# A change to a kernel

A Trainium2 kernel in raw Bass. Each change is traced through the code before it is run; then its result is given, and at the end why.

## The inputs

From the reference program:

~~~python
D_MODEL = 1024
BATCH = 1
SEQ = 256
DEPTH = 1
DEC_BATCH = 8
DEC_SEQ = 8
PAST_LEN = 2048
PAGE_SIZE = 128
MIX_WIDTH = D_MODEL
ATTN_WIDTH = MIX_WIDTH // 2
CONV_CH = MIX_WIDTH - ATTN_WIDTH
N_HEADS = 8
HEAD_DIM = ATTN_WIDTH // N_HEADS
MOBA_BLOCK = 256
MOBA_TOPK = 3
Q_CHUNK = 32
CONV_K = 31
GN_GROUPS = 8
D_FF = ((8 * D_MODEL // 3 + 255) // 256) * 256
DEEPNORM_ALPHA = (2.0 * DEPTH) ** 0.25
DEEPNORM_BETA = (8.0 * DEPTH) ** -0.25
LN_EPS = 1e-5
NEG_INF = -1e30
kernel_name = 'hymba_moba_conformer_macaron_decoder_step'
_drawn_inputs = setup_inputs
def setup_inputs(seed: int = 0) -> dict:
    key = jax.random.key(seed)
    ks = jax.random.split(key, 32)
    n_pages = PAST_LEN // PAGE_SIZE
    n_pool = (DEC_BATCH * n_pages * 5) // 4
    f32 = jnp.float32
    def nrm(k, shape, s):
        return jax.random.normal(k, shape, f32) * s
    w_in = nrm(ks[8], (DEPTH, D_MODEL, 3 * ATTN_WIDTH + 2 * CONV_CH), D_MODEL ** -0.5)
    w_in = w_in.at[:, :, 2 * ATTN_WIDTH:3 * ATTN_WIDTH].multiply(DEEPNORM_BETA)
    page_table = jax.random.permutation(ks[5], n_pool)[:DEC_BATCH * n_pages].reshape(DEC_BATCH, n_pages).astype(jnp.int32)
    return {
        'x_prompt': nrm(ks[0], (BATCH, SEQ, D_MODEL), 1.0),
        'x_sample': nrm(ks[1], (DEC_BATCH, DEC_SEQ, D_MODEL), 1.0),
        'cache_k': nrm(ks[2], (DEPTH, n_pool, N_HEADS, PAGE_SIZE, HEAD_DIM), 1.0),
        'cache_v': nrm(ks[3], (DEPTH, n_pool, N_HEADS, PAGE_SIZE, HEAD_DIM), 1.0),
        'state_conv': nrm(ks[4], (DEPTH, DEC_BATCH, CONV_K - 1, CONV_CH), 1.0),
        'page_table': page_table,
        'c_prompt': nrm(ks[6], (BATCH, D_MODEL), 1.0),
        'c_sample': nrm(ks[7], (DEC_BATCH, D_MODEL), 1.0),
        'w_ada': nrm(ks[9], (DEPTH, D_MODEL, 9 * D_MODEL), D_MODEL ** -0.5),
        'b_ada': nrm(ks[10], (DEPTH, 9 * D_MODEL), 0.02),
        'ffn1_wg': nrm(ks[11], (DEPTH, D_MODEL, D_FF), D_MODEL ** -0.5),
        'ffn1_wu': nrm(ks[12], (DEPTH, D_MODEL, D_FF), D_MODEL ** -0.5),
        'ffn1_wd': nrm(ks[13], (DEPTH, D_FF, D_MODEL), D_FF ** -0.5 * DEEPNORM_BETA),
        'w_in': w_in,
        'w_dw': nrm(ks[14], (DEPTH, CONV_K, CONV_CH), CONV_K ** -0.5),
        'b_dw': nrm(ks[15], (DEPTH, CONV_CH), 0.02),
        'gn_g': 1.0 + nrm(ks[16], (DEPTH, CONV_CH), 0.05),
        'gn_b': nrm(ks[17], (DEPTH, CONV_CH), 0.02),
        'beta_attn': 1.0 + nrm(ks[18], (DEPTH, ATTN_WIDTH), 0.05),
        'beta_conv': 1.0 + nrm(ks[19], (DEPTH, CONV_CH), 0.05),
        'w_out': nrm(ks[20], (DEPTH, MIX_WIDTH, D_MODEL), MIX_WIDTH ** -0.5 * DEEPNORM_BETA),
        'ffn2_wg': nrm(ks[21], (DEPTH, D_MODEL, D_FF), D_MODEL ** -0.5),
        'ffn2_wu': nrm(ks[22], (DEPTH, D_MODEL, D_FF), D_MODEL ** -0.5),
        'ffn2_wd': nrm(ks[23], (DEPTH, D_FF, D_MODEL), D_FF ** -0.5 * DEEPNORM_BETA),
        'ln_g': 1.0 + nrm(ks[24], (DEPTH, 3, D_MODEL), 0.05),
        'ln_b': nrm(ks[25], (DEPTH, 3, D_MODEL), 0.02),
    }
def setup_inputs(seed=0):
    import zlib
    import numpy as np
    out = dict(_drawn_inputs(seed))
    spreads = {}
    factors = {'b_dw': 8.0, 'gn_g': 7.606, 'gn_b': 22.089, 'beta_attn': 64.0, 'beta_conv': 8.0}
    for name, (base, spread) in spreads.items():
        noise = np.random.default_rng([zlib.crc32(name.encode()), seed]).standard_normal(out[name].shape)
        drawn = base * np.exp(spread * noise) if base else spread * noise
        out[name] = __import__('jax').numpy.asarray(drawn.astype(out[name].dtype))
    for name, factor in factors.items():
        out[name] = (out[name] * factor).astype(out[name].dtype)
    return out
~~~

## The kernel

This version passes the check below. Parts that the changes do not touch are left out, as marked.

~~~python
from contextlib import ExitStack
import numpy as np
import concourse.bass as bass
from concourse import mybir
F32 = mybir.dt.float32
F32R = mybir.dt.float32r
I32 = mybir.dt.int32
U32 = mybir.dt.uint32
ALU = mybir.AluOpType
ACT = mybir.ActivationFunctionType
AX = mybir.AxisListType.X
P = 128
D = 1024
NCH = D // P
SEQ = 256
DB, DT = 8, 8
NS = DB * DT
T = SEQ + NS
NH, HD = 8, 64
AW = NH * HD
NHP = AW // P
CC = 512
NCC = CC // P
TAPS = 31
ST = TAPS - 1
PAST, PAGE, BLK = 2048, 128, 256
NPG = PAST // PAGE
NBLK = PAST // BLK
# ... lines 29 to 35 left out
RING = 4
UMAX = NF // 2 * UC
CB = ST + SEQ + DB * (ST + DT)
SB = ST + DT
QPITCH = P + DT
QB = 64 + P + DT + NHP * 2 * QPITCH
C_ID, C_LN, C_GN, C_REL, C_SEL = 0, P, 2 * P, 3 * P, 6 * P
C_POS = C_SEL + 16
C_OWN = C_POS + P
C_IOTA = C_OWN + 120
C_RC = C_IOTA + 8
C_M = C_RC + 8
# ... lines 48 to 54 stand in the diff
    c[:, C_ID:C_ID + P] = np.eye(P)
    c[:, C_LN:C_LN + P] = 1.0 / D
    c[:, C_GN:C_GN + P] = (p[:, None] // 64 == p[None, :] // 64) / 64.0
    for at, q0, keys in ((0, 0, P), (P, P, 2 * P)):
        rel = np.arange(keys)[None, :] - (q0 + p[:, None])
        c[:, C_REL + at:C_REL + at + keys] = np.where(rel <= 0, rel, -3e34)
    for r in range(18):
# ... lines 62 to 64 left out
    m = 2.0 ** (-(h + 1.0))
    key = np.arange(120) - 56
    ok = (key[None, :] >= 0) & (key[None, :] <= t[:, None]) & (r[:, None] == 0)
    c[:, C_OWN:C_OWN + 120] = np.where(ok, m[:, None] * (key[None, :] - t[:, None]), NEG)
    c[:, C_IOTA:C_IOTA + 8] = np.arange(8)[None, :]
    c[:, C_RC:C_RC + 8] = m[:, None] * (BLK * np.arange(8)[None, :] - PAST + (r - t)[:, None])
    c[:, C_M] = m
# ... lines 72 to 77 stand in the diff
WIN_ORDER = [8, 9, 6, 7, 2, 3, 4, 5, 0, 1]
MIX_ORDER = [4, 5, 6, 7, 0, 1, 2, 3]
def raw_count(turn):
    before = KV0 // RING
    return 16 * (turn + 1) if turn < before else 16 * (turn + 1 - KVN // RING) + 64 * (KVN // RING)
def raw_count_w(phase, u, turns=0):
    return raw_count((phase[1] + u) // RING) + 16 * turns
def raw_count_kv(kvi, turns=0):
    return 16 * (KV0 // RING) + 64 * (kvi // RING + 1) + 64 * turns
def build(nc, i, o):
    es = ExitStack()
    with es:
        def sb(name, shape, dt=F32, stack=es):
            return stack.enter_context(nc.sbuf_tensor(name, shape, dt))
        def sem(name):
            return es.enter_context(nc.semaphore(name))
        bank = es.enter_context(nc.psum_tensor("bank", [P, 8, 512], F32))
        con = sb("con", [P, C_N])
        xT = sb("xT", [P, NCH, T])
        yT = sb("yT", [P, NCH, T])
        mh = sb("mh", [P, NCH, T], F32R)
        ml = sb("ml", [P, NCH, T], F32R)
        adaT = sb("adaT", [P, 72, 9])
        raw = sb("raw", [P, RING, UMAX])
# ... lines 102 to 105 left out
        dwT = sb("dwT", [P, TAPS * NCC])
# ... lines 107 to 109 left out
        tmp = sb("tmp", [P, 4, T])
        rows = tmp[:, :, :].rearrange("p a t -> p (a t)")[0:18, 0:2 * UC].rearrange("p (s c) -> p s c", s=2)
        with ExitStack() as scope:
            hh = sb("hh", [P, NF, T], F32R, scope)
            hl = sb("hl", [P, NF, T], F32R, scope)
        with ExitStack() as scope:
            xrow = sb("xrow", [P, 3, D], F32, scope)
            prow = sb("prow", [P, 4, P], F32, scope)
        with ExitStack() as scope:
            yrow = sb("yrow", [P, 3, D], F32, scope)
        with ExitStack() as scope:
            uT = sb("uT", [P, 12, T], F32, scope)
            cbuf = sb("cbuf", [P, NCC, CB], F32, scope)
            s = sb("s", [P, 2, PAST // 2 + NS], F32, scope)
            pT = sb("pT", [P, 2 * NBLK * P], F32, scope)
            po = sb("po", [NS, 2 * P], F32, scope)
            qbh = sb("qbh", [P, QB], F32R, scope)
            qbl = sb("qbl", [P, QB], F32R, scope)
            koh = sb("koh", [P, NH, NS], F32R, scope)
            kol = sb("kol", [P, NH, NS], F32R, scope)
            vtok = sb("vtok", [P, 2, AW], F32, scope)
            vsam = sb("vsam", [NS, AW], F32, scope)
            gsum = sb("gsum", [P, 2, 8], F32, scope)
            gate = sb("gate", [P, 2, 8], F32, scope)
            gmax = sb("gmax", [P, 2, 8], F32, scope)
            gidx = sb("gidx", [P, 2, 8], U32, scope)
            gidf = sb("gidf", [P, 2, 8], F32, scope)
            hit = sb("hit", [P, 2, 8, 3], F32, scope)
            ebase = sb("ebase", [P, 2, 8], F32, scope)
            bmax = sb("bmax", [P, 2, 9], F32, scope)
            nmax = sb("nmax", [P, 2], F32, scope)
# ... lines 141 to 147 stand in the diff
        khn, kln, qh, ql = (t_[:, n, 0:NHP * NS].rearrange("p (m t) -> p m t", m=NHP)
                            for t_, n in ((mh, 0), (ml, 0), (mh, 1), (ml, 1)))
        sflat = s[:, :, :].rearrange("p b c -> p (b c)")
        strow = pT[0:4 * ST, 0:2 * CC].rearrange("p (g c) -> p g c", g=2)
        ps_ = sflat[:, 0:768].rearrange("p (a c) -> p a c", a=2)
        ksam = sflat[0:NS, 768:768 + AW]
        cout = sflat[0:ST, 1280:1280 + CC]
# ... lines 155 to 160 stand in the diff
        ident = con[:, C_ID:C_ID + P]
        lnones = con[:, C_LN:C_LN + P]
        gnones = con[:, C_GN:C_GN + P]
        ld_con, ld_par, ld_x, ld_pages, ld_state = sem("ld_con"), sem("ld_par"), sem("ld_x"), sem("ld_pages"), sem("ld_state")
        raw_in = [sem(f"raw_in{k}") for k in range(RING)]
        w_hi, w_lo, w_used = sem("w_hi"), sem("w_lo"), sem("w_used")
        par_t, x_t, c_silu, c_hi, c_lo, par_ready, x_in = (sem(n) for n in ("par_t", "x_t", "c_silu", "c_hi", "c_lo", "par_ready", "x_in"))
        ada_row, ada_t, ada_out = (sem(n) for n in ("ada_row", "ada_t", "ada_out"))
        m_ready, mh_ready, ml_ready, ax_ready, y_ready = (sem(n) for n in ("m_ready", "mh_ready", "ml_ready", "ax_ready", "y_ready"))
        mean_ready, yc_ready, sq_ready, sq_used, var_ready, std_ready, xn_ready, x_ready = (
            sem(n) for n in ("mean_ready", "yc_ready", "sq_ready", "sq_used", "var_ready", "std_ready", "xn_ready", "x_ready"))
        g_ready = [sem("g_ready1"), sem("g_ready2")]
        silu_ready = [sem("silu_ready1"), sem("silu_ready2")]
        u_ready = [sem("u_ready1"), sem("u_ready2")]
        h_ready = [sem("h_ready1"), sem("h_ready2")]
        hh_ready = [sem("hh_ready1"), sem("hh_ready2")]
        hl_ready = [sem("hl_ready1"), sem("hl_ready2")]
        n_ready = sem("n_ready")
        dve_step, act_step, pool_step = sem("dve_step"), sem("act_step"), sem("pool_step")
        win_mm, sig_ready, glu_ready, u_out = (sem(n) for n in ("win_mm", "sig_ready", "glu_ready", "u_out"))
        tok_t, tok_out, st_t, st_in, gl_t, gl_out = (sem(n) for n in ("tok_t", "tok_out", "st_t", "st_in", "gl_t", "gl_out"))
        pad_ready, conv_ready = sem("pad_ready"), sem("conv_ready")
        ps_mm, ps_ready, pmax_ready, pexp, pp_ready, pp_t, pp_out, pv_mm, pv_out = (
            sem(n) for n in ("ps_mm", "ps_ready", "pmax_ready", "pexp", "pp_ready", "pp_t", "pp_out", "pv_mm", "pv_out"))
        ko_hi, ko_lo, q_zero, q_hi, q_lo = (
            sem(n) for n in ("ko_hi", "ko_lo", "q_zero", "q_hi", "q_lo"))
        qs_hi, qs_lo, gs_copy, gsum_ready, gate_mm, nmax_ready, swap_mm, rsum_mm = (
            sem(n) for n in ("qs_hi", "qs_lo", "gs_copy", "gsum_ready", "gate_mm", "nmax_ready", "swap_mm", "rsum_mm"))
# ... lines 189 to 194 stand in the diff
        stored_early = sem("stored_early")
        N_EARLY = 1 + 3 * DB + 4
        block = es.enter_context(nc.Block())
        def up_pairs(eng, body):
            body(0, 0)
            with eng.Fori(0, 4) as g:
                body(1 + 2 * g, 1)
# ... lines 202 to 205 left out
        def _(sp):
            sp.dma_start(con[:, :], i["consts"]).then_inc(ld_con, 16)
# ... lines 208 to 212 left out
            sp.dma_start(prow[0:TAPS * NCC, 2, :], i["w_dw"].rearrange("o k (r f) -> (o k r) f", f=P)).then_inc(ld_par, 16)
            sp.dma_start(prow[0:8, 3, :], i["c_prompt"].rearrange("b (r f) -> (b r) f", f=P)).then_inc(ld_par, 16)
            sp.dma_start(prow[8:72, 3, :], i["c_sample"].rearrange("b (r f) -> (b r) f", f=P)).then_inc(ld_par, 16)
            def slot_of(phase, u):
                return (phase[1] + u) % RING
            def load(phase, u, src, size, wait, turns=0):
# ... lines 219 to 221 left out
                sp.dma_start(raw[:, k, 0:size].rearrange("p (k c) -> p k c", c=UC), src).then_inc(raw_in[k], 16)
            def w_free(phase, u):
                return (w_lo, phase[0] + u - RING + 1)
            def cols(w, c):
# ... lines 226 to 229 left out
            sp.dma_start(xrow[0:NS, 2, :], i["x_sample"].rearrange("b t f -> (b t) f")).then_inc(ld_x, 16)
            sp.dma_start(pages[:, :], i["page_table"].rearrange("b n -> (b n)").unsqueeze(0)).then_inc(ld_pages, 16)
            sp.dma_start(o["conv_sample_new"][0, :, 0:ST - DT, :], i["state_conv"][0, :, DT:ST, :]).then_inc(stored, 16)
# ... lines 233 to 253 left out
            def load_pages(cache, seq, c, k, wait):
                sp.wait_ge(*wait)
                for x in range(4):
                    page = sp.value_load(pages[0:1, bass.ds(NPG * seq + 4 * c + x, 1)], min_val=0, max_val=NPOOL - 1)
                    sp.dma_start(raw[64 * (x % 2):64 * (x % 2) + 64, k % RING, 1024 * (x // 2):1024 * (x // 2) + 1024]
                                 .rearrange("p (h f) -> p h f", h=NH),
                                 cache[0][bass.ds(page, 1)].rearrange("a h (p r) d -> p (a h) (r d)", r=2)).then_inc(raw_in[k % RING], 16)
# ... lines 261 to 263 left out
            def kv_round(j, j_is_1):
                for k in range(8):
                    if k >= RING:
                        wait = (kt_ready, 16 * j + 2 * (k - RING) + 2)
                    elif j_is_1:
                        wait = (kt_ready, 2 * (k + RING) + 2)
                    else:
                        wait = (v_used, 8 * (j - 2) + k + RING + 1)
                    load_pages(i["cache_k"], 2 * j + k // 4, k % 4, k, wait)
                for k in range(8):
                    wait = (kt_ready, 16 * j + 2 * (k + RING) + 2) if k < RING else (v_used, 8 * (j - 1) + k - RING + 1)
# ... lines 275 to 292 left out
        def _(pool):
            def scale_x(n):
                pool.wait_ge(m_ready, (8, 16, 32)[n])
                pool.tensor_scalar(xT[:, :, :], xT[:, :, :], ALPHA, None, ALU.mult).then_inc(ax_ready, 1)
# ... lines 297 to 304 left out
            pool.wait_ge(glu_ready, NCC)
# ... lines 306 to 308 left out
            for c in range(NCC):
                acc = yT[:, NCC + c, :]
                sam = cbuf[:, c, ST + SEQ:CB].rearrange("p (b k) -> p b k", b=DB)
                for k in range(TAPS):
# ... lines 313 to 316 left out
                    pool.tensor_scalar(to[:, SEQ:T].rearrange("p (b t) -> p b t", b=DB), sam[:, :, k:k + DT], w, *more).then_inc(pool_step, 1)
                    steps += 1
                    if k:
                        pool.wait_ge(pool_step, steps)
                        last = k == TAPS - 1
                        pool.tensor_tensor(acc, acc, to, ALU.add).then_inc(conv_ready if last else pool_step, 1)
# ... lines 323 to 326 left out
        def _(act):
            def hi(phase, u, size=NCH * UC, more=0):
                k = (phase[1] + u) % RING
                act.wait_ge(raw_in[k], raw_count_w(phase, u) + 16 // RING * more)
                if phase[0] + u >= 2:
                    act.wait_ge(w_used, phase[0] + u - 1 + more)
                act.copy(whi[:, u % 2, 0:size], raw[:, k, 0:size]).then_inc(w_hi, 1)
# ... lines 334 to 336 left out
            act.copy(chl[:, :, 0:9].rearrange("p k r -> p r k"), cT[:, :].rearrange("p (r k) -> p r k", r=9)).then_inc(c_hi, 1)
# ... lines 338 to 345 left out
            def ada_unit(u, u_, more=0):
# ... lines 347 to 349 left out
                act.copy(rows[:, u_ % 2, :], bank[0:18, u_ % 2, 0:UC]).then_inc(ada_row, 1)
# ... lines 351 to 356 left out
            def split_m(n0):
                for n in range(NCH):
                    act.wait_ge(m_ready, n0 + n + 1)
                    act.copy(mh[:, n, :], yT[:, n, :]).then_inc(mh_ready, 1)
            def up(ffn, phase, down):
                gr, sr, hr, hhr = g_ready[ffn], silu_ready[ffn], h_ready[ffn], hh_ready[ffn]
                def body(pair, pair_):
                    more = 2 * (pair - pair_)
                    for cc in range(2):
# ... lines 366 to 371 left out
                        act.activation(tmp[:, cc, :], bank[:, cc, 0:T], ACT.Silu).then_inc(sr, 1)
# ... lines 373 to 377 left out
                    for cc in range(2):
                        act.wait_ge(hr, 2 * pair + cc + 1)
                        act.copy(hh[:, bass.ds(2 * pair + cc, 1), :].rearrange("p a t -> p (a t)"), tmp[:, 2 + cc, :]).then_inc(hhr, 1)
# ... lines 381 to 387 left out
            def norm(n):
                for q in range(4):
# ... lines 390 to 392 left out
                    act.activation(tmp[:, 2 * (q % 2):2 * (q % 2) + 2, :], yT[:, 2 * q:2 * q + 2, :], ACT.Square).then_inc(sq_ready, 1)
                act.wait_ge(var_ready, n + 1)
                act.activation(tmp[:, 0, :], bank[:, 1, 0:T], ACT.Sqrt, bias=con[:, C_EPS:C_EPS + 1]).then_inc(std_ready, 1)
                for q in range(NCH):
                    act.wait_ge(xn_ready, 4 * n + q // 2 + 1)
                    act.activation(xT[:, q, :], yT[:, q, :], ACT.Identity, scale=par1[:, 72 + 8 * n + q:73 + 8 * n + q],
                                   bias=par1[:, 96 + 8 * n + q:97 + 8 * n + q]).then_inc(x_ready, 1)
                    if n < 2 and q >= 1:
                        act.wait_ge(m_ready, 8 * (1 + 2 * n) + q)
                        act.copy(mh[:, q - 1, :], yT[:, q - 1, :]).then_inc(mh_ready, 1)
                if n < 2:
                    act.wait_ge(m_ready, 8 * (2 + 2 * n))
                    act.copy(mh[:, 7, :], yT[:, 7, :]).then_inc(mh_ready, 1)
# ... lines 406 to 409 left out
            for u, b in enumerate(WIN_ORDER):
                for cc in range(2):
# ... lines 412 to 414 left out
                    if c >= 16:
                        act.activation(yT[:, c - 16, :], src, ACT.Sigmoid).then_inc(sig_ready, 1)
                    elif c < 4:
                        act.mul(uT[:, c, :], src, HD ** -0.5).then_inc(u_out, 1)
                    elif c < 12:
                        act.copy(uT[:, c, :], src).then_inc(u_out, 1)
                if u < 8:
                    hi(WIN, u + 2)
            for g in range(2):
                act.wait_ge(st_t, g + 1)
                act.copy(cbuf[:, :, ST + SEQ + 4 * g * SB:ST + SEQ + 4 * (g + 1) * SB].rearrange("p c (b k) -> p c b k", b=4)[:, :, :, 0:ST],
                         bank[:, 4 + g, 0:480].rearrange("p (c b k) -> p c b k", c=NCC, b=4)).then_inc(st_in, 1)
            dst = [vtok[:, 0, :], vtok[:, 1, :], vsam[:, :], ktok[:, 0, :], ktok[:, 1, :], ksam]
            for n in range(6):
                act.wait_ge(tok_t, n + 1)
                w = P if n % 3 < 2 else NS
                act.copy(dst[n], bank[0:w, n % 4, :]).then_inc(tok_out, 1)
            act.wait_ge(glu_ready, NCC)
            act.copy(gsam.rearrange("p c (b t) -> p c b t", b=DB),
                     cbuf[:, :, ST + SEQ:CB].rearrange("p c (b k) -> p c b k", b=DB)[:, :, :, ST:SB]).then_inc(gs_copy, 1)
            act.wait_ge(gl_t, 1)
            act.copy(cout, bank[0:ST, 6, :]).then_inc(gl_out, 1)
            act.wait_ge(gl_t, 2)
            act.copy(csam, bank[0:NS, 7, :]).then_inc(gl_out, 1)
# ... lines 439 to 441 left out
            act.copy(qh, uT[:, 0:NHP, SEQ:T]).then_inc(qs_hi, 1)
# ... lines 443 to 448 left out
            for t_, name in ((vtok, "v_prompt_new"), (ktok, "k_prompt_new")):
                for pg in range(2):
                    act.dma_start(o[name][0, 0, pg].rearrange("h p d -> p h d"), t_[:, pg, :].rearrange("p (h d) -> p h d", h=NH)).then_inc(stored_early, 16)
            for b in range(DB):
                r = slice(DT * b, DT * b + DT)
                act.dma_start(o["v_sample_new"][0, b].rearrange("h t d -> t h d"), vsam[r, :].rearrange("t (h d) -> t h d", h=NH)).then_inc(stored_early, 16)
                act.dma_start(o["k_sample_new"][0, b].rearrange("h t d -> t h d"), ksam[r, :].rearrange("t (h d) -> t h d", h=NH)).then_inc(stored_early, 16)
                act.dma_start(o["conv_sample_new"][0, b, ST - DT:ST, :], csam[r, :]).then_inc(stored_early, 16)
            act.dma_start(o["conv_prompt_new"][0, 0], cout).then_inc(stored_early, 16)
            def prompt_exp(h):
                act.wait_ge(pmax_ready, h + 1)
                for q, (a, b) in enumerate(((0, P), (P, 3 * P))):
                    ins = act.activation(ps_[:, h % 2, a:b], ps_[:, h % 2, a:b], ACT.Exp, bias=pm[:, h % 2, q:q + 1],
                                         accum_out=pz[:, h % 2, q:q + 1])
                ins.then_inc(pexp, 1)
            def prompt_turned(h):
# ... lines 465 to 467 left out
                act.copy(ppT[:, h % 2, :], bank[:, 2 + h % 2, 0:384]).then_inc(pp_out, 1)
                if h % 2:
                    act.wait_ge(pv_mm, h + 1)
                    act.copy(yT[:, h // 2, 0:SEQ], bank[:, 4 + h // 2 % 2, 0:SEQ]).then_inc(pv_out, 1)
            for h in range(NH):
# ... lines 473 to 475 left out
            prompt_turned(NH - 1)
            def q_high(j, b2, first=False):
                if first:
                    act.wait_ge(qs_hi, 1)
                elif b2:
                    act.wait_ge(own_ready, 2 * j + 1)
                else:
                    act.wait_ge(own_ready, 2 * j)
                for r in range(2):
                    for e in range(2):
                        at = 64 * r + QPITCH * e
                        ins = act.copy(qbh[64 * r:64 * r + 64, at:at + NHP * 2 * QPITCH].rearrange("p (m c) -> p m c", m=NHP)[:, :, 0:DT],
# ... lines 488 to 493 stand in the diff
                        act.wait_ge(kt_ready, 16 * j + 2 * k + hf + 1)
                        if hf == 0 and not (first and k < 2):
                            act.wait_ge(k_used, 8 * j + k - 1)
                        act.copy(kh[:, k % 2, 2 * hf:2 * hf + 2, :], bank[:, 2 * hf:2 * hf + 2, :]).then_inc(kt_hi, 1)
                    if k == 4:
                        q_high(j, 1)
                act.wait_ge(eb_ready, j + 1)
                for b2 in range(2):
                    ins = act.activation(s[:, b2, :], s[:, b2, :], ACT.Exp, bias=ebias[:, b2:b2 + 1], accum_out=rt[:, b2:b2 + 1])
                ins.then_inc(ex_ready, 1)
                if not last:
                    q_high(j + 1, 0)
                for r in range(4):
                    act.wait_ge(pt_ready, 5 * j + r + 1)
# ... lines 508 to 513 stand in the diff
                pair_body(j)
            pair_body(3, last=True)
            for c in range(NCC):
                act.wait_ge(gc_ready, c + 1)
# ... lines 518 to 524 stand in the diff
            for n, c in enumerate(MIX_ORDER):
                act.wait_ge(m_ready, 16 + n + 1)
                act.copy(mh[:, c, :], yT[:, c, :]).then_inc(mh_ready, 1)
                if n == NCC - 1:
# ... lines 529 to 534 stand in the diff
                else:
                    hi(UP2, u - 2)
            norm(1)
            up(1, UP2, DN2)
            down(DN2, None)
            norm(2)
            for n in range(6):
                act.wait_ge(out_t, n + 1)
                tt, half = n // 2, n % 2
                w = P if tt < 2 else NS
                act.copy(yrow[0:w, tt, 512 * half:512 * half + 512], bank[0:w, 2 + n, :]).then_inc(out_row, 1)
        @block.vector
        def _(dve):
            step = [0]
            def link(ins):
                ins.then_inc(dve_step, 1)
                step[0] = step[0] + 1
                dve.wait_ge(dve_step, step[0])
            def lo(phase, u, size=NCH * UC, more=0):
                k = (phase[1] + u) % RING
                dve.wait_ge(w_hi, phase[0] + u + 1 + more)
                dve.tensor_tensor(wlo[:, u % 2, 0:size], raw[:, k, 0:size], whi[:, u % 2, 0:size].bitcast(F32), ALU.subtract).then_inc(w_lo, 1)
# ... lines 557 to 562 left out
            link(dve.tensor_scalar(one, one, 1.0, None, ALU.add))
            dve.wait_ge(c_hi, 1)
            dve.tensor_tensor(chl[:, :, 9:18].rearrange("p k r -> p r k"), cT[:, :].rearrange("p (r k) -> p r k", r=9),
                              chl[:, :, 0:9].rearrange("p k r -> p r k").bitcast(F32), ALU.subtract).then_inc(c_lo, 1)
            lo(ADA, 0)
            lo(ADA, 1)
            def ada_turn(u, u_):
                dve.wait_ge(ada_t, u + 1)
                dve.tensor_tensor(adaT[:, bass.ds(2 * u, 2), :], bank[:, 2 + u_ % 2, 0:18].rearrange("p (c r) -> p c r", c=2),
                                  par1[:, bass.ds(2 * u, 2)].unsqueeze(2).to_broadcast([P, 2, 9]), ALU.add).then_inc(ada_out, 1)
# ... lines 573 to 592 left out
            def modulate(sub, n, count):
# ... lines 594 to 597 left out
                dve.tensor_tensor(samples(y), samples(y), per_seq(sh), ALU.add).then_inc(m_ready, 1)
            def low(n, count):
                dve.wait_ge(mh_ready, count)
                dve.tensor_tensor(ml[:, n, :], yT[:, n, :], mh[:, n, :].bitcast(F32), ALU.subtract).then_inc(ml_ready, 1)
            def add_residual(sub, n, src, ready):
# ... lines 603 to 606 left out
                dve.tensor_tensor(samples(yT[:, n, :]), samples(yT[:, n, :]), samples(xT[:, n, :]), ALU.add).then_inc(y_ready, 1)
            def up(ffn, phase, down):
# ... lines 609 to 614 left out
                def body(pair, pair_):
                    low_next(pair, pair_, 0)
                    for cc in range(2):
# ... lines 618 to 621 left out
                        dve.tensor_tensor(tmp[:, 2 + cc, :], bank[:, 2 + cc, 0:T], tmp[:, cc, :], ALU.mult).then_inc(hr, 1)
                    low_next(pair, pair_, 1)
                    for cc in range(2):
                        dve.wait_ge(hhr, 2 * pair + cc + 1)
                        f = bass.ds(2 * pair + cc, 1)
                        dve.tensor_tensor(hl[:, f, :].rearrange("p a t -> p (a t)"), tmp[:, 2 + cc, :],
                                          hh[:, f, :].rearrange("p a t -> p (a t)").bitcast(F32), ALU.subtract).then_inc(hlr, 1)
# ... lines 629 to 641 left out
            def norm(n):
                dve.wait_ge(mean_ready, n + 1)
                dve.wait_ge(y_ready, 8 * (n + 1))
                for q in range(4):
                    y = yT[:, 2 * q:2 * q + 2, :]
                    dve.tensor_tensor(y, y, bank[:, 0:1, 0:T].to_broadcast([P, 2, T]), ALU.subtract).then_inc(yc_ready, 1)
# ... lines 648 to 650 left out
                def scale(q):
                    y = yT[:, 2 * q:2 * q + 2, :]
                    dve.tensor_tensor(y, y, tmp[:, 1:2, :].to_broadcast([P, 2, T]), ALU.mult).then_inc(xn_ready, 1)
# ... lines 654 to 673 left out
            for u, b in enumerate(WIN_ORDER):
                if u < 8:
                    lo(WIN, u + 2)
                if u in (2, 3):
                    for cc in range(2):
# ... lines 679 to 683 left out
                        dve.tensor_tensor(cbuf[:, c, ST + SEQ:CB].rearrange("p (b k) -> p b k", b=DB)[:, :, ST:SB],
                                          samples(src), samples(yT[:, c, :]), ALU.mult).then_inc(glu_ready, 1)
            def prompt_scores(h):
# ... lines 687 to 690 left out
                dve.scalar_tensor_tensor(sc, con[:, C_REL:C_REL + 384], 2.0 ** -(h + 1), bank[:, h % 2, 0:384], ALU.mult, ALU.add).then_inc(ps_ready, 1)
                dve.wait_ge(ps_ready, h + 1)
                dve.tensor_reduce(pm[:, h % 2, 0:1], sc[:, 0:P], AX, ALU.max, negate=True)
                dve.tensor_reduce(pm[:, h % 2, 1:2], sc[:, P:3 * P], AX, ALU.max, negate=True).then_inc(pmax_ready, 1)
            def prompt_probs(h):
# ... lines 696 to 698 left out
                dve.tensor_scalar(ps_[:, h % 2, P:3 * P], ps_[:, h % 2, P:3 * P], pr[:, h % 2, 1:2], None, ALU.mult).then_inc(pp_ready, 1)
# ... lines 700 to 703 left out
            prompt_probs(NH - 1)
            dve.wait_ge(qs_hi, 1)
            dve.tensor_tensor(kln, uT[:, 4:8, SEQ:T], khn.bitcast(F32), ALU.subtract)
            dve.tensor_tensor(ql, uT[:, 0:NHP, SEQ:T], qh.bitcast(F32), ALU.subtract).then_inc(qs_lo, 1)
# ... lines 708 to 712 left out
            def q_low(j, b2, first=False):
                if first:
                    dve.wait_ge(qs_lo, 1)
                dve.wait_ge(q_hi, 2 * j + b2 + 1)
                for r in range(2):
                    for e in range(2):
                        at = 64 * r + QPITCH * e
                        ins = dve.tensor_copy(qbl[64 * r:64 * r + 64, at:at + NHP * 2 * QPITCH].rearrange("p (m c) -> p m c", m=NHP)[:, :, 0:DT],
                                              ql[64 * e:64 * e + 64, :, bass.ds(DT * (2 * j + b2), DT)].bitcast(F32))
                ins.then_inc(q_lo, 1)
            def score_chunk(j, g):
                b2, n = g // 2, 4 * (g % 2)
                dve.wait_ge(k_used, 8 * j + 2 * g + 2)
                sbk = bank[:, 4 + g % 2, :].rearrange("p (n k) -> p n k", n=4)
                sc = s[:, b2, P * n:P * n + 512].rearrange("p (n k) -> p n k", n=4)
                dve.tensor_reduce(gsum[:, b2, n:n + 4], sbk, AX, ALU.add)
                dve.scalar_tensor_tensor(sc, con[:, C_POS:C_POS + P].unsqueeze(1).to_broadcast([P, 4, P]), con[:, C_M:C_M + 1], sbk,
# ... lines 730 to 746 stand in the diff
                        dve.wait_ge(kt_hi, 16 * j + 2 * k + hf + 1)
                        dve.tensor_tensor(kl[:, k % 2, 2 * hf:2 * hf + 2, :], bank[:, 2 * hf:2 * hf + 2, :],
                                          kh[:, k % 2, 2 * hf:2 * hf + 2, :].bitcast(F32), ALU.subtract).then_inc(kt_lo, 1)
                    if k == 2 and not first:
                        dve.wait_ge(pt_ready, 5 * j)
                    if k == 4:
                        q_low(j, 1)
# ... lines 754 to 757 left out
                for b2 in range(2):
                    ins = dve.tensor_tensor(s[:, b2, PAST // 2:], bank[:, 6, NS * b2:NS * b2 + NS],
                                            con[:, bass.ds(C_OWN + 56 - DT * (2 * j + b2), NS)], ALU.add)
# ... lines 761 to 763 left out
                link(dve.tensor_copy(gate[:, :, :], bank[:, 6, 256:272].rearrange("p (b n) -> p b n", b=2)))
                dve.tensor_reduce(bmax[:, 0:1, 8:9], s[:, 0:1, PAST // 2:], AX, ALU.max)
                for b2 in range(2):
                    ins = dve.max(gmax[:, b2, :], gate[:, b2, :])
                link(ins)
                dve.tensor_reduce(bmax[:, 1:2, 8:9], s[:, 1:2, PAST // 2:], AX, ALU.max)
                for b2 in range(2):
                    ins = dve.max_index(gidx[:, b2, :], gmax[:, b2, :], gate[:, b2, :])
                link(ins)
                link(dve.tensor_copy(gidf[:, :, :], gidx[:, :, :]))
                for b2 in range(2):
                    ins = dve.tensor_tensor(hit[:, b2], con[:, C_IOTA:C_IOTA + 8].unsqueeze(2).to_broadcast([P, 8, 3]),
                                            gidf[:, b2, 0:3].unsqueeze(1).to_broadcast([P, 8, 3]), ALU.is_equal)
                link(ins)
                link(dve.tensor_reduce(ebase[:, :, :], hit[:, :, :, :], AX, ALU.add))
                link(dve.tensor_scalar(ebase[:, :, :], ebase[:, :, :], -1.0, -NEG, ALU.add, ALU.mult))
                link(dve.tensor_tensor(ebase[:, :, :], ebase[:, :, :], con[:, C_RC:C_RC + 8].unsqueeze(1).to_broadcast([P, 2, 8]), ALU.add))
                link(dve.tensor_tensor(bmax[:, :, 0:8], bmax[:, :, 0:8], ebase[:, :, :], ALU.add))
                dve.tensor_reduce(nmax[:, :], bmax[:, :, :], AX, ALU.max, negate=True).then_inc(nmax_ready, 1)
                for b2 in range(2):
                    sc = s[:, b2, 0:PAST // 2].rearrange("p (n k) -> p n k", n=NBLK)
                    dve.tensor_tensor(sc, sc, ebase[:, b2, :].unsqueeze(2).to_broadcast([P, NBLK, P]), ALU.add)
                dve.wait_ge(swap_mm, j + 1)
                dve.tensor_tensor(ebias[:, :], nmax[:, :], bank[:, 6, 288:290], ALU.min).then_inc(eb_ready, 1)
                dve.wait_ge(rsum_mm, j + 1)
                link(dve.reciprocal(ri[:, :], bank[:, 6, 320:322]))
# ... lines 790 to 803 stand in the diff
            step[0] = before + 2 * PAIR_STEPS
            pair_body(3, last=True)
# ... lines 806 to 812 stand in the diff
                link(dve.reciprocal(tmp[:, c, :], tmp[:, c, :]))
                dve.tensor_tensor(y, y, tmp[:, c, :], ALU.mult).then_inc(gx_ready, 1)
            for c in range(NCC):
                dve.wait_ge(gy_ready, c + 1)
                dve.tensor_scalar(yT[:, NCC + c, :], tmp[:, c, :], par2[:, 16 + c:17 + c], None, ALU.mult).then_inc(m_ready, 1)
                if c:
                    low(NCC + c - 1, 16 + c)
# ... lines 820 to 826 stand in the diff
                dve.tensor_scalar(yT[:, c, :], yT[:, c, :], par2[:, 12 + c:13 + c], None, ALU.mult).then_inc(m_ready, 1)
                if c:
                    low(c - 1, 16 + NCC + c)
            low(NHP - 1, 24)
            dve.wait_ge(ax_ready, 2)
            for u in range(WOUT[2]):
                if u < 2:
# ... lines 834 to 844 left out
        def _(pe):
# ... lines 846 to 849 left out
            pe.transpose(bank[:, 0, 256:380], prow[0:TAPS * NCC, 2, :], ident[0:124, 0:124])
            pe.transpose(bank[:, 1, 0:72], prow[0:72, 3, :], ident[0:72, 0:72]).then_inc(par_t, 1)
            pe.wait_ge(ld_x, 32)
            for n in range(6):
                tt, half = n // 2, n % 2
                w = P if tt < 2 else NS
# ... lines 856 to 964 left out
            pe.wait_ge(glu_ready, NCC)
# ... lines 966 to 1005 left out
            def scores(j, k, hf, first):
                g, b2 = k // 2, k // 4
                pe.wait_ge(kt_lo, 16 * j + 2 * k + hf + 1)
                if hf == 0 and k % 4 == 0:
                    pe.wait_ge(q_lo, 2 * j + b2 + 1)
# ... lines 1011 to 1025 left out
            def page_view(k, pp, h):
                at = 1024 * pp + P * h
                return raw[:, k % RING, at:at + P]
            def raw_wait(k, kv4, turns):
                pe.wait_ge(raw_in[k % RING], raw_count_kv(RING * (kv4 + k // RING)) + turns)
            def pair_keys(j, kv4, turns, first=False):
                for k in range(8):
                    raw_wait(k, kv4, turns)
                    for hf in range(2):
                        if not (first and k == 0):
                            pe.wait_ge(kt_lo, 16 * j + 2 * k + hf - 1)
                        for h in range(4 * hf, 4 * hf + 4):
                            for pp in range(2):
                                at = BLK * (h % 2) + P * pp
                                ins = pe.transpose(bank[:, h // 2, at:at + P], page_view(k, pp, h), ident)
                        ins.then_inc(kt_ready, 1)
                        if k:
                            scores(j, k - 1, hf, first)
                        if k == 4 and hf:
                            own_scores(0)
                scores(j, 7, 0, first)
                scores(j, 7, 1, first)
                own_scores(1)
            def parities(ready, count, matrix, at, src, n, done):
                pe.wait_ge(ready, count)
                pe.matmul(bank[:, 6, at:at + n], con[:, matrix:matrix + P], src, start=True, stop=True).then_inc(done, 1)
            def gate_sum(j):
                parities(gsum_ready, j + 1, C_SUM, 256, gsum[:, :, :].rearrange("p b n -> p (b n)"), 16, gate_mm)
            def max_swap(j):
                parities(nmax_ready, j + 1, C_SWAP, 288, nmax[:, :], 2, swap_mm)
            def prob_sum(j):
                parities(ex_ready, j + 1, C_SUM, 320, rt[:, :], 2, rsum_mm)
            def pair_probs(j):
                pe.wait_ge(p_ready, j + 1)
                for r in range(4):
                    if r >= 2:
                        pe.wait_ge(pt_evac, 5 * j + r - 1)
                    for x in range(4):
                        n = 4 * (r % 2) + x
                        ins = pe.transpose(bank[:, 4 + r % 2, P * x:P * x + P], s[:, r // 2, P * n:P * n + P], ident)
                    ins.then_inc(pt_ready, 1)
# ... lines 1067 to 1096 stand in the diff
            pair_keys(0, 0, 0, first=True)
            gate_sum(0)
            max_swap(0)
            prob_sum(0)
            pair_probs(0)
# ... lines 1102 to 1120 stand in the diff
                    if u >= 2:
                        pe.wait_ge(y_ready, 8 + 2 * (u - 2) + cc + 1)
                    ready = (lambda n: pe.wait_ge(ml_ready, 16 + n + 1)) if u == 0 and cc == 0 else None
                    ins = product(4 + 2 * (u % 2) + cc, u % 2, cc, m_parts(MIX_ORDER), ready=ready)
                    ins.then_inc(n_ready if cc == 0 else w_used, 1)
            norm(1)
            up(1, UP2, 24)
            down(1, DN2, 16)
            norm(2)
            for n in range(6):
                tt, half = n // 2, n % 2
                w = P if tt < 2 else NS
# ... lines 1133 to 1139 left out
_OUTS = [("y_prompt", (1, SEQ, D)), ("y_sample", (DB, DT, D)), ("k_prompt_new", (1, 1, SEQ // PAGE, NH, PAGE, HD)),
         ("v_prompt_new", (1, 1, SEQ // PAGE, NH, PAGE, HD)), ("conv_prompt_new", (1, 1, ST, CC)),
         ("k_sample_new", (1, DB, NH, DT, HD)), ("v_sample_new", (1, DB, NH, DT, HD)), ("conv_sample_new", (1, DB, ST, CC))]
# ... lines 1143 to 1146 left out
    arrays, ins, outs = {}, {}, {}
# ... lines 1148 to 1150 left out
        ins[name] = nc.dram_tensor(f"in_{name}", a.shape, mybir.dt.from_np(a.dtype), kind="ExternalInput").ap()
# ... lines 1152 to 1156 left out
~~~

## The check

Each version is built for the chip and then run in the instruction-level simulator with its race detector on. The run must end, and the outputs must be finite and agree with the reference within bounds. A version can fail by a data race, a semaphore race, a deadlock, NaN or inf, wrong values, a read of memory that it has not written, or a refusal by the build. The simulator fills memory that was never written with NaN and refuses most reads of bytes that still belong to an earlier tile.

## Change 1, to the kernel above

~~~diff
--- before.py
+++ after.py
@@ -48,7 +48,8 @@
 C_EPS = C_M + 1
 C_SUM = C_EPS + 1
 C_SWAP = C_SUM + P
-C_N = C_SWAP + P
+C_HEAD = C_SWAP + P
+C_N = C_HEAD + 4
 def constants():
     c = np.zeros((P, C_N), np.float32)
     p = np.arange(P)
@@ -72,6 +73,7 @@
     c[:, C_EPS] = EPS
     c[:, C_SUM:C_SUM + P] = p[:, None] % 64 == p[None, :] % 64
     c[:, C_SWAP:C_SWAP + P] = (p[:, None] + 64) % P == p[None, :]
+    c[:, C_HEAD:C_HEAD + 4] = h[:, None] % 4 == np.arange(4)[None, :]
     return c
 ADA, UP1, DN1, WIN, WOUT, UP2, DN2 = (0, 0, 36), (36, 36, 22), (58, 58, 8), (66, 66, 10), (76, 140, 4), (80, 144, 22), (102, 166, 8)
 KV0, KVN = 76, 64
@@ -141,7 +143,6 @@
             ebias = sb("ebias", [P, 2], F32, scope)
             rt = sb("rt", [P, 2], F32, scope)
             ri = sb("ri", [P, 2], F32, scope)
-            aodd = sb("aodd", [P, NHP, 2, DT], F32, scope)
             pm = sb("pm", [P, 2, 2], F32, scope)
             pz = sb("pz", [P, 2, 2], F32, scope)
             pr = sb("pr", [P, 2, 2], F32, scope)
@@ -155,6 +156,9 @@
         ppT = pT[:, 0:768].rearrange("p (a c) -> p a c", a=2)
         ktok = pT[:, 1024:2048].rearrange("p (g c) -> p g c", g=2)
         csam = tmp[:, :, :].rearrange("p a t -> p (a t)")[0:NS, 2 * T:2 * T + CC]
+        tmp2 = tmp[:, 2:4, :].rearrange("p a t -> p (a t)")
+        ahead = tmp2[:, 0:8 * HD].rearrange("p (b h d) -> p b h d", b=2, h=4)
+        arow = tmp2[:, 8 * HD:10 * HD].rearrange("p (b d) -> p b d", b=2)
         gsam = yT[:, 0, 0:NCC * NS].rearrange("p (c k) -> p c k", c=NCC)
         kh = whi[:, :, 0:2048].rearrange("p s (m c) -> p s m c", m=NHP)
         kl = wlo[:, :, 0:2048].rearrange("p s (m c) -> p s m c", m=NHP)
@@ -189,6 +193,7 @@
         kt_ready, kt_hi, kt_lo, k_used, s_evac, own_ready, eb_ready, ex_ready, p_ready, pt_ready, pt_evac, v_used, av_evac = (
             sem(n) for n in ("kt_ready", "kt_hi", "kt_lo", "k_used", "s_evac", "own_ready", "eb_ready", "ex_ready", "p_ready",
                              "pt_ready", "pt_evac", "v_used", "av_evac"))
+        acc_ready, arow_ready, at_mm = sem("acc_ready"), sem("arow_ready"), sem("at_mm")
         gm_mm, gc_ready, gq_ready, gv_mm, gs_ready, gx_ready, gy_ready = (
             sem(n) for n in ("gm_mm", "gc_ready", "gq_ready", "gv_mm", "gs_ready", "gx_ready", "gy_ready"))
         out_t, out_row, stored = sem("out_t"), sem("out_row"), sem("stored")
@@ -488,6 +493,10 @@
                                        qh[64 * e:64 * e + 64, :, bass.ds(DT * (2 * j + b2), DT)].bitcast(F32))
                 ins.then_inc(q_hi, 1)
             q_high(0, 0, True)
+            def attn_out(j):
+                act.wait_ge(at_mm, j + 1)
+                act.copy(yT[:, 0:NHP, bass.ds(SEQ + 2 * DT * j, 2 * DT)].rearrange("p m (b t) -> p m b t", b=2),
+                         bank[:, 7, 0:NS].rearrange("p (b m t) -> p m b t", b=2, m=NHP)).then_inc(av_evac, 1)
             def pair_body(j, first=False, last=False):
                 for k in range(8):
                     for hf in range(2):
@@ -508,6 +517,8 @@
                     act.copy(pT[:, 512 * r:512 * r + 512], bank[:, 4 + r % 2, :]).then_inc(pt_evac, 1)
                 act.wait_ge(pt_ready, 5 * j + 5)
                 act.copy(po[:, :], bank[0:NS, 6, 0:2 * P]).then_inc(pt_evac, 1)
+                if not first:
+                    attn_out(j - 1)
             act.wait_ge(stored_early, 16 * N_EARLY)
             pair_body(0, first=True)
             with act.Fori(1, 3) as j:
@@ -518,7 +529,7 @@
                 act.activation(tmp[:, c, :], yT[:, NCC + c, :], ACT.Square).then_inc(gq_ready, 1)
             for c in range(NCC):
                 act.wait_ge(gv_mm, c + 1)
-                act.activation(tmp[:, c, :], bank[:, c, 0:T], ACT.Sqrt, bias=con[:, C_EPS:C_EPS + 1]).then_inc(gs_ready, 1)
+                act.activation(tmp[:, c, :], bank[:, 4 + c, 0:T], ACT.Sqrt, bias=con[:, C_EPS:C_EPS + 1]).then_inc(gs_ready, 1)
             for c in range(NCC):
                 act.wait_ge(gx_ready, c + 1)
                 act.activation(tmp[:, c, :], yT[:, NCC + c, :], ACT.Silu, scale=par2[:, 4 + c:5 + c], bias=par2[:, 8 + c:9 + c]).then_inc(gy_ready, 1)
@@ -529,6 +540,7 @@
                     act.wait_ge(k_used, 32)
                     hi(WOUT, 0)
                     hi(WOUT, 1)
+                    attn_out(3)
             for u in range(WOUT[2]):
                 if u < 2:
                     hi(WOUT, u + 2)
@@ -730,17 +742,15 @@
                                          ALU.mult, ALU.add).then_inc(s_evac, 1)
                 dve.wait_ge(s_evac, 4 * j + g + 1)
                 dve.tensor_reduce(bmax[:, b2, n:n + 4], sc, AX, ALU.max)
-            def attn_out(j):
-                dve.wait_ge(v_used, 8 * j + 8)
-                acc = bank[:, 7, 0:2 * P].rearrange("p (b m e r t) -> p m e b r t", b=2, m=NHP, e=2, r=2)
-                for e in range(2):
-                    ins = dve.tensor_copy(aodd[64 * e:64 * e + 64, :, :, :], acc[64:P, :, e, :, 1, :])
-                link(ins)
-                for e in range(2):
-                    r = slice(64 * e, 64 * e + 64)
-                    ins = dve.tensor_tensor(yT[r, 0:NHP, bass.ds(SEQ + 2 * DT * j, 2 * DT)].rearrange("p m (b t) -> p m b t", b=2),
-                                            acc[0:64, :, e, :, 0, :], aodd[r, :, :, :], ALU.add)
-                ins.then_inc(av_evac, 1)
+            def attn_rows(j):
+                for b2 in range(2):
+                    dve.wait_ge(acc_ready, 2 * j + b2 + 1)
+                    for g in range(4):
+                        rr = slice(32 * g, 32 * g + 32)
+                        acc = bank[rr, 2 * b2 + g % 2, :].rearrange("p (h r d) -> p h r d", h=4, r=2)[:, :, g // 2, :]
+                        ins = dve.tensor_tensor(ahead[rr, b2], acc, con[rr, C_HEAD:C_HEAD + 4].unsqueeze(2).to_broadcast([32, 4, HD]), ALU.mult)
+                    link(ins)
+                    dve.tensor_reduce(arow[:, b2, :], ahead[:, b2].rearrange("p h d -> p d h"), AX, ALU.add).then_inc(arow_ready, 1)
             def pair_body(j, first=False, last=False):
                 for k in range(8):
                     for hf in range(2):
@@ -790,14 +800,14 @@
                 dve.tensor_scalar(s[:, 0, :], s[:, 0, :], ri[:, 0:1], None, ALU.mult)
                 dve.tensor_scalar(s[:, 1, :], s[:, 1, :], ri[:, 1:2], None, ALU.mult).then_inc(p_ready, 1)
                 if not first:
-                    attn_out(j - 1)
+                    attn_rows(j - 1)
                 if not last:
                     q_low(j + 1, 0)
             q_low(0, 0, True)
             dve.wait_ge(stored_early, 16 * N_EARLY)
             pair_body(0, first=True)
             before = step[0]
-            PAIR_STEPS = 11
+            PAIR_STEPS = 12
             with dve.Fori(1, 3) as j:
                 step[0] = before + PAIR_STEPS * (j - 1)
                 pair_body(j)
@@ -806,7 +816,7 @@
             for c in range(NCC):
                 dve.wait_ge(gm_mm, c + 1)
                 y = yT[:, NCC + c, :]
-                dve.tensor_tensor(y, y, bank[:, c, 0:T], ALU.subtract).then_inc(gc_ready, 1)
+                dve.tensor_tensor(y, y, bank[:, 4 + c, 0:T], ALU.subtract).then_inc(gc_ready, 1)
             for c in range(NCC):
                 dve.wait_ge(gs_ready, c + 1)
                 y = yT[:, NCC + c, :]
@@ -820,7 +830,7 @@
             low(7, 16 + NCC)
             lo(WOUT, 0)
             lo(WOUT, 1)
-            attn_out(3)
+            attn_rows(3)
             dve.wait_ge(av_evac, 4)
             dve.wait_ge(pv_out, 4)
             for c in range(NHP):
@@ -1067,30 +1077,36 @@
                 for b2 in range(2):
                     ins = pe.transpose(bank[0:NS, 6, P * b2:P * b2 + P], s[:, b2, PAST // 2:], ident)
                 ins.then_inc(pt_ready, 1)
-            def pair_values(j, kv4, turns, first=False, between=None):
+            def pair_values(j, kv4, turns, between=None):
                 pe.wait_ge(pt_evac, 5 * j + 5)
-                if not first:
-                    pe.wait_ge(av_evac, j)
                 for k in range(8):
                     c, b2 = k % 4, k // 4
                     raw_wait(k, kv4, turns)
                     for pp in range(2):
                         n = NBLK * b2 + 2 * c + pp
-                        probs = pT[:, P * n:P * n + P].rearrange("p (r h t) -> p h r t", r=2, h=NH)
-                        for h in range(NH):
-                            at = P * b2 + 16 * h
-                            ins = pe.matmul(bank[:, 7, at:at + 16], page_view(k, pp, h), probs[:, h], start=(k == 0 and pp == 0 and h == 0),
-                                            stop=False, skip_group_check=True)
-                    if k < 7:
-                        ins.then_inc(v_used, 1)
+                        for hf in range(2):
+                            at = 1024 * pp + 512 * hf
+                            ins = pe.matmul(bank[:, 2 * b2 + hf, :], pT[:, P * n:P * n + P], raw[:, k % RING, at:at + 512],
+                                            start=(c == 0 and pp == 0), stop=False)
+                    ins.then_inc(v_used, 1)
                     if between is not None and k in between:
                         between[k]()
+                    if c == 3:
+                        for hf in range(2):
+                            ins = pe.matmul(bank[:, 2 * b2 + hf, :].rearrange("p (h r d) -> p h r d", h=4, r=2)[:, :, 0, :],
+                                            po[:, P * b2:P * b2 + P], vsam[:, 256 * hf:256 * hf + 256].rearrange("k (h d) -> k h d", h=4),
+                                            start=False, stop=True)
+                        ins.then_inc(acc_ready, 1)
+            def attn_turn(j, first=False):
+                if not first:
+                    pe.wait_ge(av_evac, j)
                 for b2 in range(2):
-                    for h in range(NH):
-                        at = P * b2 + 16 * h
-                        ins = pe.matmul(bank[0:64, 7, at:at + DT], vsam[:, HD * h:HD * h + HD], po[:, P * b2 + DT * h:P * b2 + DT * h + DT],
-                                        start=False, stop=True, skip_group_check=True)
-                ins.then_inc(v_used, 1)
+                    pe.wait_ge(arow_ready, 2 * j + b2 + 1)
+                    for e in range(2):
+                        cols = con[:, C_SUM:C_SUM + NS].rearrange("p (m e t) -> p m e t", m=NHP, e=2)[:, :, e, :]
+                        at = 32 * b2
+                        ins = pe.matmul(bank[64 * e:64 * e + 64, 7, at:at + 32], arow[:, b2, :], cols, start=True, stop=True)
+                ins.then_inc(at_mm, 1)
             pe.wait_ge(ko_lo, 1)
             pe.wait_ge(gl_out, 2)
             pe.wait_ge(pv_out, 4)
@@ -1102,19 +1118,21 @@
             def next_pair(j, kv4, turns, first=False):
                 pe.wait_ge(pt_evac, 5 * j)
                 pair_keys(j, kv4, turns)
-                pair_values(j - 1, kv4 + 2, turns, first, {0: lambda: gate_sum(j), 2: lambda: max_swap(j), 5: lambda: prob_sum(j)})
+                pair_values(j - 1, kv4 + 2, turns, {0: lambda: gate_sum(j), 2: lambda: max_swap(j), 5: lambda: prob_sum(j)})
                 pair_probs(j)
+                attn_turn(j - 1, first)
             next_pair(1, 2, 0, first=True)
             with pe.Fori(2, 4) as j:
                 next_pair(j, 6, 64 * 4 * (j - 2))
             pe.wait_ge(pt_evac, 20)
             pe.wait_ge(conv_ready, NCC)
             for c in range(NCC):
-                pe.matmul(bank[:, c, 0:T], gnones, yT[:, NCC + c, :], start=True, stop=True).then_inc(gm_mm, 1)
+                pe.matmul(bank[:, 4 + c, 0:T], gnones, yT[:, NCC + c, :], start=True, stop=True).then_inc(gm_mm, 1)
             for c in range(NCC):
                 pe.wait_ge(gq_ready, c + 1)
-                pe.matmul(bank[:, c, 0:T], gnones, tmp[:, c, :], start=True, stop=True).then_inc(gv_mm, 1)
+                pe.matmul(bank[:, 4 + c, 0:T], gnones, tmp[:, c, :], start=True, stop=True).then_inc(gv_mm, 1)
             pair_values(3, 14, 0)
+            attn_turn(3)
             for u in range(WOUT[2]):
                 pe.wait_ge(w_lo, WOUT[0] + u + 1)
                 for cc in range(2):
~~~

### Trace

1. The diff, hunk by hunk.
 - Constants: `C_HEAD` adds four columns to `con`, a mask `h % 4`.
 - `aodd` is removed. `ahead` (columns 0:512) and `arow` (512:640) are views on `tmp[:, 2:4, :]`.
 - New semaphores: `acc_ready`, `arow_ready`, `at_mm`.
 - ACT: `attn_out(j)` copies bank 7 to `yT` and increments `av_evac`. It runs at the end of `pair_body(j+1)`, and as `attn_out(3)` after `hi(WOUT, 1)`.
 - Group norm moves from banks 0..3 to banks 4..7 on PE, ACT and DVE.
 - DVE: `attn_rows` replaces `attn_out`; `PAIR_STEPS` goes from 11 to 12.
 - PE: `pair_values` writes banks 0..3 instead of bank 7 and drops its `av_evac` wait. `attn_turn` writes bank 7 and carries that wait.

2. Does the value product hold the right numbers? `pT` columns are (r h t), so output row 64r+8h+t. The raw columns `1024*pp + 512*hf` hold four heads by (r d), from the load's `"p (a h) (r d)"`. For g=0, rows 0:32 are r=0, heads 0..3, bank `2*b2`, r-slice 0. For g=3, rows 96:128 are r=1, heads 4..7, bank `2*b2+1`, r-slice 1. The mask `h % 4` keeps the matching head of the four, and the reduce over h gives [128, 64]. The own-token product writes only the r=0 columns, which rows r=0 read; rows r=1 there are never selected. The values agree.

3. Does `attn_turn` put them back? The left operand `arow[:, b2, :]` is 128 by 64, so the output is 64 rows of d. `cols` takes (m, e, t) of `C_SUM`, with ones where p%64 equals 16m+8e+t, which sums r=0 and r=1 of head 2m+e. The output lands at partitions 64e, columns 32*b2 + (m t). ACT reads it as `(b m t) -> p m b t`, 2*4*8 = 64 columns. The two starts in one quadrant use disjoint columns, and each group is one matmul, so nothing is lost.

4. Is the start flag in `pair_values` sound? Each of banks 0..3 is started once, at c=0, pp=0, with all 512 columns and 128 rows. The Trainium skill's PSUM page says such a start clears the bits of the bank over the quadrants written and later matmuls add. The last matmul addresses 256 of the columns with `stop=True`, without `skip_group_check`. That page says the stop flag has no effect on the chip; the text does not show how the builder treats it, so nothing is concluded there.

5. Banks 0..3 against the key transposes. `scores(j, 7, 1)` waits `kt_lo` at 16j+16, so the DVE reads of all four banks, and the ACT reads before them, are done before `pair_values(j-1)`. In reverse, the next `pair_keys` follows `attn_turn(j-1)`, which waits `arow_ready` 2(j-1)+2, incremented after the reads of `acc`. Closed for j=1, 2, 3. While DVE reads banks 0 and 1 for b2=0, PE writes banks 2 and 3.

6. `tmp[:, 2:4]`. `csam` is there until its stores, closed by `stored_early` before `pair_body(0)`. The group norm's `tmp[:, c, :]` squares follow `gc_ready`, hence `gm_mm`, which PE issues after `attn_turn(2)` read `arow`. `attn_rows(3)` comes after DVE itself read `tmp[:, c, :]` for all c and then waited in `low(7, 16 + NCC)` for `mh_ready`, which ACT increments only after the last of these reads gave its `m_ready`. Pool's scratch `to` is in lines left out; its place is not decided.

7. Counts. Visible links in a DVE pair body: gate, max, index, gidf, hit, ebase reduce, scalar, two adds, reciprocal = 10; with the former one of `attn_out` 11, now with two 12. The first pair has 10 and its total is taken from `step[0]`. `v_used` is 8 per pair as before: eight in the loop now, formerly seven plus one. `acc_ready` is 2 per pair, `at_mm` 1, `av_evac` 1.

8. Deadlock? In the pair j body DVE gives `p_ready` after `rsum_mm`, which PE issues at k=5 of `pair_values(j-1)`; then `attn_rows` needs `acc_ready` 2j, given at k=7. PE runs `pair_probs` and waits `arow_ready`; ACT evacuates and waits `at_mm`. At the tail, DVE needs `w_hi` for `lo(WOUT, 0)` and `lo(WOUT, 1)`, given by `hi` before ACT blocks in `attn_out(3)`. No cycle.

9. From the pair attention through the group norm, bank 7 now has two users: the turned attention and group norm c=3. Which line orders them? The PE order at the end is `next_pair(3)`, closing with `attn_turn(2)` which writes `bank[..., 7, 0:64]` and brings `at_mm` to 3; then `pe.wait_ge(pt_evac, 20)`, `pe.wait_ge(conv_ready, NCC)`, and four matmuls to `bank[:, 4 + c, 0:T]` without waits between, so c=3 overwrites bank 7, columns 0:320.
 The reader is ACT: in `pair_body(3, last=True)`, `act.copy(po...)` brings `pt_evac` to 20, and only after that `attn_out(2)` waits `at_mm` 3 and copies bank 7, giving `av_evac` 3.

10. Can either PE wait imply that copy? `pt_evac` reaches 20 with the `po` copy, one instruction before `attn_out(2)`. `conv_ready` comes from Pool's convolution, whose printed lines wait on `glu_ready` and `pool_step`, nothing of ACT's attention copies. The wait `av_evac` 3 stands in `attn_turn(3)`, after the group norm matmuls and `pair_values(3)`. The `gq_ready` waits do follow `attn_out(2)` on ACT, but they guard only the second set of matmuls. So the c=3 mean matmul and ACT's read of bank 7 have only `at_mm` in common, and it orders the read after the first write, not before the second. Time is short too: ACT starts its copy on the completion of `at_mm`, while PE goes straight on with three matmuls and then c=3.

11. Is bank 6 the same? Group norm c=2 writes columns 0:320 of bank 6. ACT's `po` read is covered by `pt_evac` 20, and DVE's reads there precede `p_ready` 4. Banks 4 and 5 are covered by `pt_evac` too. `attn_turn(3)` over the group norm's bank 7 is ordered by `gs_ready` through DVE to `arow_ready` 8. WOUT's bank 7 product needs `ml_ready` after `av_evac` 4.

12. Weighing: the arithmetic, counts and tail order close; one access pair does not. The PE write of bank 7 for group norm c=3 against ACT's `attn_out(2)` read is unordered on every schedule, and the Trainium skill's PSUM page also calls a TensorE write with a ScalarE read on one bank and quadrant a collision. The forecast is that the race detector reports this pair first.

Verdict before the run: it fails with a data race (chance of passing: 5 in 100).

### Result

The version failed with a data race.

~~~text
PsumBankConflict: PSUM bank conflict (core 0): PE WRITE(bank) and the earlier Activation READ(bank) both use PSUM bank 7, partitions 0-31, and nothing orders them: the earlier instruction is Activation instruction #408 and engine PE is only synchronized with Activation instructions through #407.
Prior Instruction I-4801 : ACT TensorCopy wait:S[at_mm]>=3 out=[dt.float32@yT_set+288:[[2560, 128], [320, 4], [1, 16]]] in=[dt.float32@bank_set+3584:[[4096, 128], [8, 4], [32, 2], [1, 8]]]  update:S[av_evac]++1
Current Instruction I-10150 :  PE Matmult out=[dt.float32@bank_set+3584:[[4096, 128], [1, 320]]] in=[dt.float32@yT_set+2240:[[2560, 128], [1, 320]], dt.float32@con_set+256:[[1310, 128], [1, 128]]] start_tensor_calc=True stop_tensor_calc=True tile_size=(128, 128) tile_position=(0, 0)  update:S[gm_mm]++1
~~~

## Trying a fix

Steps 9 and 10 found this: Activation #408, waiting `at_mm` >= 3, is the bank 7 read in `attn_out(2)`; PE's I-10150, updating `gm_mm`, is the c=3 mean matmul. PE must wait for `av_evac` 3 before those matmuls.

~~~diff
--- before.py
+++ after.py
@@ -1126,4 +1126,5 @@
                 next_pair(j, 6, 64 * 4 * (j - 2))
             pe.wait_ge(pt_evac, 20)
+            pe.wait_ge(av_evac, 3)
             pe.wait_ge(conv_ready, NCC)
             for c in range(NCC):
~~~

`av_evac` reaches 3 on completion of `attn_out(2)`, so the c=3 write follows the read. That copy needs only `at_mm` 3, already issued by PE, so no cycle arises; the fourth increment needs `attn_turn(3)`, which comes later on PE. Bank 7's later users are ordered as step 11 found. The remaining risk is a second fault in the tail, in lines left out or in the values, which the stopped run never reached. A pass is likely. Chance of passing: 89 in 100.

The patched version passed the check.

The run confirms that this fault is gone and that no further one in the tail stops the check; the patched version was not run on a chip. It is a cure. Its wait also holds the matmuls for c=0, 1 and 2, which write banks 4, 5 and 6, so their possible overlap with the bank 7 copy is given up. A wait placed just before c=3 would mend it too.

## Why change 1 failed

The rule that decides the case is that accesses by two engines to one PSUM bank in the same 32-partition quadrant need an order between them. In the kernel before the change, group norm used banks 0..3, and `pair_values` rewrote bank 7 for a later pair only behind its `pe.wait_ge(av_evac, j)`.

A chip is exposed too (not run): the Trainium skill's PSUM page says that a TensorE write meeting a ScalarE read in one bank and quadrant raises an error and mostly spoils the read, and an early write here would also destroy unread columns.

The trace in hindsight. The forecast was right. Steps 9 and 10 decided it.

One number in step 11 is off: "through DVE to `arow_ready` 8". The first write of `attn_turn(3)` into bank 7, b2=0, waits for 2*3+0+1 = 7; 8 is the wait for b2=1. The ordering still holds, since DVE passes `gs_ready` 4 before either increment.

Step 4 left open the builder's treatment of `stop=True` on 256 columns, and step 6 left Pool's scratch to left-out lines. The patched version keeps both, so the check accepts them.

To carry over. When work moves to another PSUM bank, list the other engines' last accesses to that bank and find for each a wait, direct or through other engines, on an increment made by that access or by something ordered after it; an increment from the instruction just before it on its engine does not cover it.
